# A change to a kernel

A Trainium2 kernel in raw Bass. Each change is traced through the code before it is run; then its result is given, and at the end why.

## The inputs

From the reference program:

~~~python
D_MODEL = 1024
BATCH = 1
SEQ = 512
DEPTH = 1
HEAD_DIM = 64
N_HEADS = 8
N_KV_HEADS = 2
GROUP = N_HEADS // N_KV_HEADS
WINDOW = 128
BLOCK = 128
ATTN_SCALE = HEAD_DIM ** -0.5
ATTN_WIDTH = N_HEADS * HEAD_DIM
KV_WIDTH = N_KV_HEADS * HEAD_DIM
CONV_GROUPS = 8
CONV_WIDTH = CONV_GROUPS * 64
CONV_K = 3
IN_WIDTH = ATTN_WIDTH + 2 * KV_WIDTH + 3 * CONV_WIDTH + 2 * D_MODEL
D_FF = 2816
FFN_CONV_K = 3
NORM_EPS = 1e-5
DEPTH_2 = 2
CHUNK = 64
MIX_WIDTH = D_MODEL
ATT_HEADS = 8
ATT_HEAD_DIM = 64
ATT_WIDTH = ATT_HEADS * ATT_HEAD_DIM
LEFT_CHUNKS = 8
BAND = (LEFT_CHUNKS + 1) * CHUNK
REL_CLIP = 256
RET_HEADS = 4
RET_HEAD_DIM = 128
RET_WIDTH = RET_HEADS * RET_HEAD_DIM
SPLIT_WIDTHS = (ATT_WIDTH, ATT_WIDTH, ATT_WIDTH, ATT_WIDTH,
                RET_WIDTH, RET_WIDTH, RET_WIDTH, RET_WIDTH)
IN_WIDTH_2 = sum(SPLIT_WIDTHS)
EPS = 1e-6
ROPE_BASE = 10000.0
NEG_INF = -1e30
_drawn_inputs = setup_inputs
def setup_inputs(seed=0):
    out = dict(first_inputs(seed))
    for name, value in second_inputs(seed + 1).items():
        if name != "x":
            out[name + "_2"] = value
    return out
def setup_inputs(seed=0):
    import zlib
    import numpy as np
    out = dict(_drawn_inputs(seed))
    spreads = {}
    factors = {'sinks': 7.599, 'ffn_norm': 2.922, 'rel_bias_2': 8.0, 'final_gain_2': 2.867}
    for name, (base, spread) in spreads.items():
        noise = np.random.default_rng([zlib.crc32(name.encode()), seed]).standard_normal(out[name].shape)
        drawn = base * np.exp(spread * noise) if base else spread * noise
        out[name] = __import__('jax').numpy.asarray(drawn.astype(out[name].dtype))
    for name, factor in factors.items():
        out[name] = (out[name] * factor).astype(out[name].dtype)
    return out
~~~

## The kernel

This version passes the check below. Parts that the changes do not touch are left out, as marked.

~~~python
import numpy as np
import concourse.bass as bass
from concourse import mybir
from contextlib import ExitStack
def block_then_hybrid_layers(
    nc, x, mix_norm, w_in, b_in, sinks, conv_w, w_attn_branch, w_conv_branch, w_out, ffn_norm, w_up,
    ffn_conv_w, w_down, final_norm, positions_2, norm_gain_2, w_in_2, w_out_2, rel_rev, final_gain_2,
    const_a, const_d, out,
):
    F32 = mybir.dt.float32
    F32R = mybir.dt.float32r
    I32 = mybir.dt.int32
# ... lines 13 to 17 left out
    class Line(Counter):
# ... lines 19 to 21 left out
        def put(self, ins, after, done, step):
            need = {}
            for tok in flat(after):
                src, val = tok
# ... lines 26 to 30 left out
            self.items.append(([(s.sem, v) for s, v in need.items()], ins, done, step))
            return (done, done.n) if done is not None else None
        def play(self, e):
            for waits, ins, done, step in self.items:
# ... lines 35 to 37 left out
                if done is not None:
                    i.then_inc(done.sem, step)
# ... lines 40 to 48 left out
    with ctx:
        sem = lambda n: ctx.enter_context(nc.semaphore(n))
        PE, DV, AC, PO, SP = (Line(sem("s_" + n)) for n in ("pe", "dve", "act", "pool", "sp"))
# ... lines 52 to 60 left out
        NRAW, NW = 3, 4
        RAW = sb("raw", NRAW * 1024)
        WHI = sb("whi", NW * 1024, F32R)
        WLO = sb("wlo", NW * 1024, F32R)
# ... lines 65 to 88 left out
        XMH, XML, PA, PTA, ZC, ROWS, RX, MASK = pool_plan("a_", [
# ... lines 90 to 92 left out
        _, UB, CB = pool_plan("f_", [("sums", 2048, F32), ("u", 4 * 514, F32), ("c", 4 * 512, F32)])
# ... lines 94 to 97 left out
        SUMS = at("sums", 1024, pool_off)
# ... lines 99 to 102 left out
        RS = at("rs", 512, x1_off + 4 * (4096 + 7 * 512))
# ... lines 104 to 106 left out
        YB = at("yb", 512, pool_off - 4 * 512)
        PS = [ctx.enter_context(nc.psum_tensor(f"ps{i}", [128, 512], F32)) for i in range(8)]
        bank_free = {i: [] for i in range(8)}
        def claim(bank):
            free, bank_free[bank] = bank_free[bank], None
            assert free is not None, bank
            return free
# ... lines 114 to 121 left out
        def f32(ap):
            return ap.bitcast(F32)
        def act(o, i, func=ACT.Copy, scale=1.0, bias=None, accum=None, after=()):
            kw = {"scale": scale}
            if bias is not None:
                kw["bias"] = bias
            if accum is not None:
                kw["accum_out"] = accum
            return AC.put(lambda e: e.activation(o, i, func, **kw), after, AC, 1)
        def tt(o, a, b, op, after=(), on=DV):
            return on.put(lambda e: e.tensor_tensor(o, a, b, op), after, on, 1)
        def stt(o, a, s, b, op0, op1, after=()):
            return DV.put(lambda e: e.scalar_tensor_tensor(o, a, s, b, op0, op1), after, DV, 1)
# ... lines 135 to 138 left out
        def copy(o, a, after=(), on=DV):
            return on.put(lambda e: e.tensor_copy(o, a), after, on, 1)
        def ttr(o, a, b, op0, op1, init, accum, after=()):
            return DV.put(lambda e: e.tensor_tensor_reduce(o, a, b, 1.0, init, op0, op1, accum), after, DV, 1)
        def blocks(o, i, after=()):
            return DV.put(lambda e: e.transpose(o, i), after, DV, 1)
        def add_up(o, i, after=()):
            return DV.put(lambda e: e.tensor_reduce(o, i, mybir.AxisListType.X, ALU.add), after, DV, 1)
        def memset(o, v, after=(), on=PO):
            return on.put(lambda e: e.memset(o, v), after, on, 1)
        def mm(o, l, r, start, stop, after=(), mark=False):
            return PE.put(lambda e: e.matmul(o, l, r, start=start, stop=stop), after, PE if mark else None, 1)
        def tr(o, i, ident, after=(), mark=False):
            return PE.put(lambda e: e.transpose(o, i, ident), after, PE if mark else None, 1)
        def dma(o, i, done, after=()):
# ... lines 154 to 157 left out
        def begin(work):
            n = next(work, None)
            if n is not None:
                later(n, work)
# ... lines 162 to 165 left out
        def hook():
            n_prod[0] += 1
            if n_prod[0] % 8 == 0:
                step()
# ... lines 170 to 172 left out
        def halves_later(hi, lo, src, after, free=()):
# ... lines 174 to 181 left out
            def take(self):
                self.i += 1
                k = self.ids[self.i % len(self.ids)]
                free, self.free[k] = self.free[k], None
                assert free is not None
                return k, self.aps[k], free
# ... lines 188 to 194 left out
        def plan_fm(w, m, k0=0, nk=8, on_pool=False):
            plan.append(([(0, nk, kview(w)[:, k0:k0 + nk, 128 * m:128 * m + 128])], nk, 128, on_pool))
        def plan_tm(w, k0, c0, nk, n):
            plan.append(([(0, nk, kview(w)[:, k0:k0 + nk, c0:c0 + n])], nk, n, False))
        raw_sems = [Counter(sem(f"s_raw{i}")) for i in range(NRAW)]
        class Stream:
# ... lines 201 to 203 left out
            def load(self):
# ... lines 205 to 208 left out
                parts, nk, nc_, _ = plan[i]
                base = 1024 * (i % NRAW)
                for k0, k1, src in parts:
                    dst = RAW[:, base + k0 * nc_:base + k1 * nc_].rearrange("p (k c) -> p k c", c=nc_)
                    self.raw[i] = dma(dst, src, raw_sems[i % NRAW], after=self.lo_read.get(i - NRAW, ()))
            def split(self):
                i = self.n_split
                if i >= len(plan):
                    return
                self.n_split += 1
                parts, nk, nc_, on_pool = plan[i]
                n = nk * nc_
                raw = RAW[:, 1024 * (i % NRAW):1024 * (i % NRAW) + n]
                hi = WHI[:, 1024 * (i % NW):1024 * (i % NW) + n]
                lo = WLO[:, 1024 * (i % NW):1024 * (i % NW) + n]
                free = self.done.get(i - NW, ())
                self.hi[i] = act(hi, raw, after=[self.raw[i], free])
                yield 1
                self.lo[i] = tt(lo, raw, f32(hi), ALU.subtract, after=[self.raw[i], free, self.hi[i]],
                                on=PO if on_pool else DV)
                self.lo_read[i] = self.lo[i]
                self.load()
            def take(self):
                i = self.n_take
                self.n_take += 1
                nk, nc_ = plan[i][1:3]
                b = 1024 * (i % NW)
                v = lambda t: t[:, b:b + nk * nc_].rearrange("p (k c) -> p k c", c=nc_)
                return i, v(WHI), v(WLO)
        W = Stream()
        def product(w, bank, ks, start, stop, last=False, by_k=False):
            i, wh, wl = w
            o = PS[bank][:, :]
            order = [(part, j) for part in range(3) for j in range(len(ks))]
            if by_k:
                order.sort(key=lambda a: a[1])
            for n, (part, j) in enumerate(order):
                kw, x, k = ks[j]
                s, e = start and n == 0, n == len(order) - 1
                l, tl = (wl, W.lo) if part == 2 else (wh, W.hi)
                r, tx = (x.lo, x.tl) if part == 1 else (x.hi, x.th)
                tok = mm(o, l[:, kw, :], r[:, k, :], s, stop and e, after=[tl[i], tx[k], claim(bank) if s else ()],
                         mark=e and (stop or last))
                hook()
            if last:
                W.done[i] = tok
            return tok
        class Feats:
            def __init__(self, hi, lo):
                self.hi = hi[:, :].rearrange("p (k c) -> p k c", c=512)
                self.lo = lo[:, :].rearrange("p (k c) -> p k c", c=512)
# ... lines 260 to 262 left out
        X0, X1, XM = Feats(X0H, X0L), Feats(X1H, X1L), Feats(XMH, XML)
        Hk = lambda k: H[:, 512 * k:512 * k + 512]
        h_tok = {}
        T = Slots([TMP[:, 512 * i:512 * i + 512] for i in range(5)])
        def tiles(a):
            return a.rearrange("p (t c) -> p t c", c=128)
        def rsqrt_of(src, n, scale, eps, after, on=DV, c=None):
            c = cols(3 * n) if c is None else c
            v, y, a = c[:, 0:n], c[:, n:2 * n], c[:, 2 * n:3 * n]
            t = ts(v, src, scale, eps, ALU.mult, ALU.add, after=after, on=on)
            if n == 32:
                t = ts(v[:, 16:32], src[:, 16:32], scale, None, ALU.mult, after=t, on=on)
                t = stt(v[:, 16:32], v[:, 0:16], 1e-6, v[:, 16:32], ALU.mult, ALU.add, after=t)
            t = ts(y.bitcast(I32), v.bitcast(I32), -0.5, 1597463007.0, ALU.mult, ALU.add, after=t, on=on)
            for _ in range(3):
                t = tt(a, y, y, ALU.mult, after=t, on=on)
                if on is DV:
                    t = stt(a, a, -0.5, v, ALU.mult, ALU.mult, after=t)
                    t = stt(y, a, 1.5, y, ALU.add, ALU.mult, after=t)
                else:
                    t = tt(a, a, v, ALU.mult, after=t, on=on)
                    t = ts(a, a, -0.5, 1.5, ALU.mult, ALU.add, after=t, on=on)
                    t = tt(y, a, y, ALU.mult, after=t, on=on)
            return y, t
        diag_free = []
        def make_diag(r, after):
# ... lines 289 to 291 left out
            t = tt(rl, r, rh, ALU.subtract, after=t)
            for i, part in enumerate((rh, rl)):
                d = tiles(DIAG[:, 512 * i:512 * i + 512])
                t = tt(d, IDENT.unsqueeze(1).broadcast_to([128, 4, 128]), part.unsqueeze(2).broadcast_to([128, 4, 128]),
                       ALU.mult, after=[t, diag_free])
            return t
        def spread_rows(dst, tdiag, bank, free=()):
            mm(PS[bank][:, :], ONESR[:, :], DIAG[:, 0:512], True, False, after=[tdiag, t_ones, claim(bank)])
            tp = mm(PS[bank][:, :], ONESR[:, :], DIAG[:, 512:1024], False, True, mark=True)
            diag_free[:] = [tp]
            ta = act(dst, PS[bank][:, :], after=[tp, free])
            bank_free[bank] = [ta]
            return ta
        def token_sums(n, bank):
            turned = blocks(SQ[:, 0:512 * n], SUMS[:, 0:512 * n], after=[sums_tok[i] for i in range(n)])
            part = SUMS[:, 0:16 * n]
            t = add_up(part, SQ[:, 0:512 * n].rearrange("p (j b) -> p j b", b=32), after=turned)
            yield
            o = PS[bank][:, 0:16 * n]
            yield o, mm(o, FOLD[:, :], part, True, True, after=[t, va["fold"], claim(bank)], mark=True)
# ... lines 312 to 339 left out
        for m in range(9):
            if m < 8:
                plan_fm(win, 18 + m)
                plan_fm(win, 26 + m)
            if m:
                c = slice(128 * (m - 1), 128 * m)
                plan.append(([(0, 4, kview(wab)[:, :, c]), (4, 8, kview(wcb)[:, :, c])], 8, 128, False))
        for m in range(8):
            plan_fm(wo, m)
        PARTS = [(0, 6), (6, 14), (14, 22)]
        for a, b in PARTS:
            for j in range(a, b):
                plan_fm(wup, j)
                plan_fm(wup, 22 + j)
            for m in range(8):
# ... lines 355 to 368 stand in the diff
                for m in range(8):
                    plan_fm(wo2, m)
            else:
                for half in range(2):
                    for k0 in range(0, 8, 2):
                        plan_tm(wo2, k0, 512 * half, 2, 512)
        x2 = x[0].rearrange("(t p) c -> p t c", p=128)
        xt = XTM[:, :].rearrange("p (t c) -> p t c", c=1024)
        rows = [ROWS[:, 0:128], ROWS[:, 128:256], ROWS[:, 256:384]]
        t_ones = memset(ONES[:, :], 1.0)
        t_mix = dma(rows[0][0:8, :], mix_norm[0].rearrange("(a b) -> a b", b=128), d_mix)
        t_id = dma(CA[:, 0:128], const_a[:, 0:128], d_id)
        t_x = []
        for c in range(4):
            t_x.append(dma(xt[:, :, 256 * c:256 * c + 256], x2[:, :, 256 * c:256 * c + 256], d_x[c]))
            if c == 0:
                W.load()
        W.load()
# ... lines 387 to 394 left out
        W.load()
# ... lines 396 to 398 left out
        for _ in range(NRAW - 3):
            W.load()
# ... lines 401 to 415 left out
        for _ in range(9):
            mm(PS[7][:, 0:128], ONES[:, :], ONES[:, :], True, True, after=t_ones)
        tv = tr(PS[0][:, 0:8], rows[0][0:8, :], IDENT[0:8, 0:8], after=[t_mix, t_id], mark=True)
        t_mix = copy(COLS[:, 0:8], PS[0][:, 0:8], after=tv)
        bank_free[0] = [t_mix]
        def vectors_to_columns():
            free = claim(7)
            for i, n, c0 in ((1, 82, 8), (2, 128, 90)):
                tv = tr(PS[7][:, c0:c0 + n], rows[i][0:n, :], IDENT[0:n, 0:n], after=[t_rows, t_id, free], mark=True)
            t = copy(COLS[:, 8:218], PS[7][:, 8:218], after=tv)
            bank_free[7] = [t]
# ... lines 427 to 430 left out
        def x_features(k):
            bank = 1 + k % 7
            free = claim(bank)
            for t in range(4):
                tp = tr(PS[bank][:, 128 * t:128 * t + 128], xt[:, t, 128 * k:128 * k + 128], IDENT,
                        after=[t_x[k // 2], t_id, free], mark=t == 3)
            hi, lo = X0.hi[:, k, :], X0.lo[:, k, :]
            X0.th[k] = act(hi, PS[bank][:, :], scale=MIX(k), after=[tp, t_mix])
            X0.tl[k] = stt(lo, PS[bank][:, :], MIX(k), f32(hi), ALU.mult, ALU.subtract, after=[tp, X0.th[k]])
            def rest():
                h_tok[k] = act(Hk(k), PS[bank][:, :], after=[X0.tl[k]])
                bank_free[bank] = [X0.tl[k], h_tok[k]]
            return tp, rest
        rests = {}
        for c in range(4):
            for k in (2 * c, 2 * c + 1):
                t_xtr, rests[k] = x_features(k)
            if c == 0:
                at_once(W.split())
                w0 = W.take()
            if c == 1 or c == 2:
                rests.pop(2 * c - 2)()
            if c >= 2:
                product(w0, 0, X0.ks(2 * c - 4, 2 * c - 2, 2 * c - 4), c == 2, False)
        product(w0, 0, X0.ks(4, 6, 4), False, False)
        tok0 = product(w0, 0, X0.ks(6, 8, 6), False, True, last=True)
        at_once(W.split())
        for k in (4, 6, 7):
            rests.pop(k)()
        at_once(W.split())
        ss = cols(4)
        t_sq = []
        for t in range(4):
            o, s = xt[:, t, :], ss[:, t:t + 1]
            if t % 2:
                t_sq.append(ttr(o, o, o, ALU.mult, ALU.add, 0.0, s, after=[t_xtr]))
            else:
                t_sq.append(act(o, o, ACT.Square, accum=s, after=[t_xtr]))
        t_xdead = [t_xtr, t_sq]
        rb = {}
        class Banks:
            def __init__(self, ids):
                self.ids, self.i = ids, -1
            def next(self):
                self.i += 1
                return self.ids[self.i % len(self.ids)]
        def scaled(bank, tok):
            k, t, free = T.take()
            a = tt(t, PS[bank][:, :], RB[:, :], ALU.mult, after=[tok, rb["rb"], free])
            bank_free[bank] = [a]
            return k, t, a
        def proj(evac):
            bank = banks.next()
            tok = product(W.take(), bank, X0.ks(0, 8), True, True, last=True)
            begin(evac(bank, tok))
            begin(W.split())
        def first_tiles(evacs, between, done=(), wait=0):
            toks = list(done)
            for i, work in enumerate(between):
                if i >= len(done):
                    b = banks.next()
                    toks.append((b, product(W.take(), b, X0.ks(0, 8), True, True, last=True, by_k=not toks)))
                begin(W.split())
                work()
            for (b, t), ev in zip(toks, evacs):
                if wait:
                    later(wait, ev(b, t))
                else:
                    begin(ev(b, t))
# ... lines 500 to 548 left out
        def evac_v(bank, tok):
# ... lines 550 to 559 left out
            src = PS[3][:, :].rearrange("p (b g d) -> p g b d", b=4, g=2)
# ... lines 561 to 580 left out
        def unit_a(g, n):
            c0 = 128 if n == 0 else 0
# ... lines 583 to 596 left out
            _, p_all, pfree = pa.take()
# ... lines 598 to 623 left out
            _, pt, tfree = pta.take()
# ... lines 625 to 662 left out
        def conv_taps(c, z, w, after, free):
            t1 = act(c, z[:, 2:514], scale=w[2], after=[after, free])
            yield 1
            t2 = stt(c, z[:, 1:513], w[1], c, ALU.mult, ALU.add, after=[after, t1])
# ... lines 667 to 707 left out
        banks = Banks([3, 5, 1, 2, 0])
        first_tiles([evac_k, evac_v, evac_q(0)], [norm_a, lambda: None, spread_a], [(0, tok0)])
        banks = Banks([1, 2, 0])
# ... lines 711 to 759 left out
        def evac_gate(j):
            def go(bank, tok):
                k, t, a = scaled(bank, tok)
                yield 1
                kk, th, free = ths.take()
# ... lines 765 to 767 left out
        def merge(m, ba, bc, tok_a, tok_c):
            (ka, tha, t_a), (kc, thc, t_cg) = gates.pop(0), gates.pop(0)
            k1, t1, f1 = T.take()
            k2, t2, f2 = T.take()
# ... lines 772 to 787 left out
        for m in range(9):
# ... lines 789 to 791 left out
            if m == 1:
                banks = Banks([0, 1, 2, 3, 4, 5, 6])
# ... lines 794 to 823 left out
        def out_tiles(nk, late, gain, scales, group):
            ws = [W.take() for _ in range(group)]
            bs = [banks.next() for _ in range(group)]
            for m, (w, b) in enumerate(zip(ws, bs)):
                product(w, b, X1.ks(0, nk - late), True, False, by_k=m == 0)
            for m in range(8):
# ... lines 830 to 832 left out
                else:
                    w, b = W.take(), banks.next()
                    tok = product(w, b, X1.ks(0, nk), True, True, last=True, by_k=m == 0)
                begin(new_h(m, b, tok, gain, scales))
                begin(W.split())
        out_tiles(8, 0, FFN, [None], 0)
        def norm_steps(eps, n=1, wait=1):
            st = {}
            def go():
                sums = token_sums(n, 7)
                next(sums)
                yield wait
                o, tok = next(sums)
                r, t = rsqrt_of(o, 16 * n, 1.0 / 1024, eps, tok, c=NRM[:, 0:48 * n])
                bank_free[7] = [t]
# ... lines 848 to 852 left out
            return st, [lambda: begin(go()), lambda: None]
# ... lines 854 to 858 left out
        def evac_up(f, slot):
            def go(bank, tok):
                ku, u, fu = ub.take()
                a = tt(u[:, 2:514], PS[bank][:, :], RB[:, :], ALU.mult, after=[tok, rb["rb"], fu])
                bank_free[bank] = [a]
# ... lines 864 to 867 left out
                if f < 22:
                    yield 1
                    kt, th, ft = T.take()
                    t1 = act(th, c, ACT.Tanh, scale=0.5, after=[tc, ft])
                    yield 1
                    t2 = stt(c, th, 1.0, c, ALU.add, ALU.mult, after=[t1, tc])
                    T.free[kt] = [t2]
                    ff[f] = (kc, c, t2)
                else:
# ... lines 877 to 879 left out
                    t3 = tt(c, g, c, ALU.mult, after=[tc, tg])
                    cb.free[kg] = [t3]
                    yield 1
                    X1.th[slot], X1.tl[slot] = yield from halves_later(
                        X1.hi[:, slot, :], X1.lo[:, slot, :], c, t3, down_done[0])
                    cb.free[kc] = [X1.th[slot], X1.tl[slot]]
            return go
        for pi, (a, b) in enumerate(PARTS):
            evs = []
            for j in range(a, b):
                evs += [evac_up(j, j - a), evac_up(22 + j, j - a)]
            if pi == 0:
                first_tiles(evs[:2], norm_steps(1e-5)[1])
                evs = evs[2:]
                rot["dec"] = dma(DEC[:, :], const_d, d_dec, after=rot["turns"])
            for ev in evs:
# ... lines 896 to 898 left out
            down_done[0] = [W.done[W.n_take - 1]]
# ... lines 900 to 913 left out
        HT = nc.dram_tensor("h_turned", (1024, 512), F32).ap()
        pd_free, spot_free = [[]], [[], []]
        SPOT = [nc.dram_tensor(f"turned_{i}", (128, 1280), F32).ap() for i in range(2)]
        def layer_b(l):
            nonlocal banks
            tok_k, tok_q, tok_v, tok_s2, bias_of = {}, {}, {}, {}, {}
            X1.th.clear()
            X1.tl.clear()
            slot_free, q_read, v_read = {s: [] for s in range(4, 8)}, {}, {}
            banks = Banks([0, 1, 2])
            def load_bias(i):
                k, o, free = ms.take()
                src = bass.AP(tensor=rel_rev.tensor, offset=rel_rev.offset + (8 * l + i) * 640, ap=[[1, 128], [1, 512]])
                t = dma(o, src, d_m[k], after=free)
                a = ts(o[:, 0:448], o[:, 0:448], -1.0, None, ALU.mult, after=t, on=PO)
                bias_of[i] = k, o, [a, tt(o[:, 448:512], AHEAD, o[:, 448:512], ALU.subtract, after=[t, t_c], on=PO)]
            ms.free[1] = [ms.free[1], W.done[W.n_take - 1]]
# ... lines 931 to 933 left out
            def views(s):
                z = sets[s % 2]
                f = lambda a, n: z[:, a:a + n]
                if s < 4:
                    return {"kh": [f(0, 512), f(512, 512)], "kl": [f(1024, 512), f(1536, 512)],
                            "q": [f(2048, 512), f(2560, 512)]}
                return {"kh": f(0, 512), "kl": f(512, 512), "qh": f(1024, 512), "ql": f(1536, 512)}
            def v_at(j, t):
                if j == 3:
                    z = SETS[:, 0:6144].rearrange("p (s c) -> p s c", c=3072)
                    return z[:, :, 2048 + 256 * t:2304 + 256 * t]
                z = X1H[:, 2048:4096] if j == 1 else SETS[:, 6144:8192]
                return z[:, 512 * t:512 * t + 512].rearrange("p (s c) -> p s c", c=256)
            def ev_k(s):
                def go(bank, tok):
                    k, t, a = scaled(bank, tok)
                    yield 1
                    v = views(s)
                    tok_k[s] = yield from double_k(v["kh"], v["kl"], t, None, a, qk_free[s % 2])
                    T.free[k] = tok_k[s]
                return go
            def ev_q(s):
                def go(bank, tok):
                    k, t, free = T.take()
                    a = stt(backwards(t), tiles(PS[bank][:, :]), -0.125, tiles(RB[:, :]), ALU.mult, ALU.mult,
                            after=[tok, rb["rb"], free])
                    bank_free[bank] = [a]
                    yield 1
                    tok_q[s] = yield from stack_q(views(s)["q"], t, None, a, qk_free[s % 2])
# ... lines 963 to 1008 stand in the diff
                    yield 1
                    k2, th, f2 = T.take()
                    t1 = act(th, t, ACT.Tanh, scale=0.5, after=[a, f2])
                    yield 1
                    k3, s2, f3 = s2s.take()
                    t2 = stt(s2, th, 1.0, t, ALU.add, ALU.mult, after=[a, t1, f3])
                    tok_s2[s] = k3, s2, t2
                    T.free[k], T.free[k2] = [t2], [t2]
                return go
            rc_tok = [None]
            def ev_r(s, hi, lo, store):
                def go(bank, tok):
                    k1, ta, f1 = T.take()
                    k2, tb, f2 = T.take()
                    o = PS[bank]
                    t1 = tt(ta, o[:, :], RC[:, :], ALU.mult, after=[tok, rc_tok[0], f1])
                    t2 = tt(tb[0:64], o[64:128, :], RS[64:128, :], ALU.mult, after=[tok, rc_tok[0], f2])
                    t3 = tt(tb[64:128], o[0:64, :], RS[0:64, :], ALU.mult, after=[tok])
                    bank_free[bank] = [t3]
                    t4 = tt(ta, ta, tb, ALU.add, after=[t1, t3], on=PO)
                    T.free[k2] = [t4]
                    yield 2
                    v = views(s)
                    store[s] = yield from halves_later(v[hi], v[lo], ta, t4, qk_free[s % 2])
                    T.free[k1] = list(store[s])
                return go
            def head(i, rest=1):
# ... lines 1036 to 1038 left out
                def score(t, o, free):
                    qs = v["q"][e][:, 128 * t:128 * t + 128]
                    n = 128 * (t + 1)
                    mm(o, qs, v["kh"][e][:, 0:n], True, False, after=[tok_k[s][e], tok_q[s][e], free])
                    return mm(o, qs, v["kl"][e][:, 0:n], False, True, mark=True)
                outs = {3: PS[3][:, :], 0: PS[4][:, 0:128], 2: PS[4][:, 128:512], 1: PS[6][:, 0:256]}
                tps = {3: score(3, outs[3], claim(3))}
                free = claim(4)
                score(0, outs[0], free)
                tps[0] = tps[2] = score(2, outs[2], free)
                tps[1] = score(1, outs[1], claim(6))
                if e == 1:
                    qk_free[s % 2] = q_read[s] = [tps[1]]
# ... lines 1052 to 1055 left out
                kp, pb, pfree = hps.take()
                p = {t: pb[:, PO_T[t]:PO_T[t] + 128 * (t + 1)] for t in range(4)}
# ... lines 1058 to 1060 left out
                def soft(t, tok):
                    return act(p[t], p[t], ACT.Exp, scale=-1.0, bias=mn[:, t:t + 1], accum=rs[:, t:t + 1], after=tok)
                tm = {t: biased(t, tps[t]) for t in (3, 0, 2, 1)}
                bank_free[3], bank_free[4], bank_free[6] = [tm[3]], [tm[2]], [tm[1]]
                ms.free[km] = [tm[1]]
                if km == 1:
                    slot_free[4].append(tm[1])
# ... lines 1068 to 1074 left out
                t_p = {t: act(p[t], p[t], scale=rd[:, t:t + 1], after=t_rd) for t in range(4)}
# ... lines 1076 to 1078 left out
                for t, k0, k1, x0, x1, dx in ((0, 0, 1, 0, 1, 1), (1, 0, 2, 1, 5, 3), (2, 0, 2, 2, 6, 3), (2, 2, 3, 7, 8, 1),
                                              (3, 0, 2, 3, 7, 3), (3, 2, 4, 8, 10, 1)):
                    tb = blocks(pd[:, x0:x1:dx, :, :], p[t][:, 128 * k0:128 * k1].rearrange("p (k i c) -> p k i c", i=4, c=32),
# ... lines 1082 to 1094 left out
                _, pt, tfree = ptbs.take()
                hi, lo = pt[:, 0:1280], pt[:, 1280:2560]
                th = act(hi, px, after=[t_px, tfree])
                yield 1
                tl = tt(lo, px, f32(hi), ALU.subtract, after=[t_px, th, tfree])
                pxs.free[kx] = [th, tl]
                yield 1
                o, free = PS[7], claim(7)
                by_q = lambda a, x0, x1: a.rearrange("p (q x) -> p q x", q=4)[:, :, 32 * x0:32 * x1]
                for kt in range(4):
                    vk = v_at(s // 2, kt)[:, s % 2, 128 * e:128 * e + 128]
                    x0, x1 = AT_K[kt], AT_K[kt] + 4 - kt
                    mm(by_q(o[:, :], kt, 4), vk, by_q(hi, x0, x1), kt == 0, False, after=[tok_v[s // 2], th, free])
                    tp = mm(by_q(o[:, :], kt, 4), vk, by_q(lo, x0, x1), False, kt == 3, after=tl, mark=kt == 3)
                ptbs.free[0] = [tp]
                if e == 1:
                    v_read[s] = [tp]
                    if s in (2, 3):
                        for free in slot_free.values():
                            free.append(tp)
# ... lines 1115 to 1118 left out
                if e == 0:
                    _, _, yfree = ybs.take()
# ... lines 1121 to 1125 left out
                t2 = tt(y, q4(o[r, :]), q4(t[r, :]), ALU.add, after=[t1, yfree])
                bank_free[7] = [t2]
                T.free[k] = [t2]
                if e == 1:
                    k3, s2, ts2 = tok_s2[s]
                    k, t, free = T.take()
                    t3 = tt(t, YB[:, :], s2, ALU.mult, after=[t2, ts2, free])
                    ybs.free[0] = [t3]
                    s2s.free[k3] = [t3]
                    yield 1
                    X1.th[s], X1.tl[s] = yield from halves_later(X1.hi[:, s, :], X1.lo[:, s, :], t, t3)
                    T.free[k] = [X1.th[s], X1.tl[s]]
            def h_final(k):
                t = tt(Hk(k), Hk(k), RB2[:, :], ALU.mult, after=[rb["rb2"], h_read[k]], on=PO)
                h_tok[k] = ts(Hk(k), Hk(k), FIN(k), None, ALU.mult, after=t, on=PO)
                slot_free[5].append(t)
# ... lines 1142 to 1145 left out
            y_half, rk_tok, rq_tok = {}, {}, {}
            def ret(i):
                s = 4 + i
                v = views(s)
                def score(kt, bank, c0, free):
                    n = 512 - 128 * kt
                    o = PS[bank][:, c0:c0 + n]
                    kk, q = slice(128 * kt, 128 * kt + 128), slice(128 * kt, 512)
                    mm(o, v["kh"][:, kk], v["qh"][:, q], True, False, after=[rk_tok[s], rq_tok[s], free])
                    mm(o, v["kh"][:, kk], v["ql"][:, q], False, False)
                    return o, mm(o, v["kl"][:, kk], v["qh"][:, q], False, True, mark=True)
                def decay(kt, o, tp):
                    a0, n = PT_K[kt], 512 - 128 * kt
                    return tt(pb[:, a0:a0 + n], o, DEC[:, 512 * i:512 * i + n], ALU.mult, after=[tp, rot["dec"], pfree])
                o0, tp0 = score(0, 3, 0, claim(3))
# ... lines 1161 to 1166 stand in the diff
                bank_free[3] = [t0]
# ... lines 1168 to 1187 stand in the diff
                    o = PS[3 + t // 2][:, 256 * (t % 2):256 * (t % 2) + 256]
                    for kt in range(t + 1):
                        c = PT_K[kt] + 128 * (t - kt)
                        mm(o, hi[:, c:c + 128], v_at(s // 2, kt)[:, s % 2, :], kt == 0, False, after=[th, tl, tok_v[s // 2], free[t // 2]])
                        tp = mm(o[:, 0:128], lo[:, c:c + 128], v_at(s // 2, kt)[:, s % 2, 0:128], False, kt == t, mark=kt == t)
                    ends.append(tp)
                ptbs.free[0] = [tp]
                qk_free[s % 2] = [tp]
                yield 1
                part = lambda a: a.rearrange("p (t c) -> p t c", c=256)
                both = [part(PS[3 + h][:, :]) for h in range(2)]
                ob = [tiles(pb[:, 256 * h:256 * h + 256]) for h in range(2)]
                tmp = [tiles(pb[:, 512 + 256 * h:768 + 256 * h]) for h in range(2)]
                t1 = [act(tmp[h], both[h][:, :, 128:256], after=[ends[2 * h + 1], th, tl]) for h in range(2)]
                yield 1
                t2 = [tt(ob[h], both[h][:, :, 0:128], tmp[h], ALU.add, after=[t1[h], tl]) for h in range(2)]
                bank_free[3], bank_free[4] = [t2[0]], [t2[1]]
                yield 1
                sc = cols(4)
# ... lines 1207 to 1213 stand in the diff
                yield 1
                free = claim(7)
                for t in range(4):
                    tp = tr(PS[7][:, 128 * t:128 * t + 128], ob[t // 2][:, t % 2, :], IDENT, after=[t5[t], free], mark=t == 3)
                rps.free[kp] = [tp]
                yield 1
                while s not in tok_s2:
                    yield 1
                k3, s2, ts2 = tok_s2[s]
                k, t, free = T.take()
                t3 = tt(t, PS[7][:, :], s2, ALU.mult, after=[tp, ts2, free])
                bank_free[7] = [t3]
                s2s.free[k3] = [t3]
                yield 1
                X1.th[s], X1.tl[s] = yield from halves_later(X1.hi[:, s, :], X1.lo[:, s, :], t, t3,
                                                             slot_free[s])
                T.free[k] = [X1.th[s], X1.tl[s]]
            def h_turn(k):
                pd = PD[:, 512 * (k % 2):512 * (k % 2) + 512]
                t = blocks(pd.rearrange("p (i t c) -> p i t c", i=4, t=4),
                           Hk(k).rearrange("p (t i c) -> p i t c", t=4, i=4), after=[h_tok[k], pd_free[0], turn_free[k % 2]])
                turn_free[k % 2] = [dma(HT[128 * k:128 * k + 128, :], pd, d_ht[k % 2], after=t)]
                h_read[k].append(t)
                yield
            def h_back(i):
                src = HT.rearrange("(x j) (i c) -> i j x c", x=32, i=4)[i]
                h_back_tok.append(dma(H[32 * i:32 * i + 32, :].rearrange("p (x c) -> p x c", c=128), src, d_hb,
                                      after=[turn_free, [h_read[k] for k in range(8)]]))
# ... lines 1242 to 1257 stand in the diff
                    at_step(49 + 3 * k, h_final(k))
            else:
                for k in range(8):
                    at_step(63 + 2 * k, h_turn(k))
                for i in range(4):
                    at_step(81 + 2 * i, h_back(i))
            n_prod[0] = 0
            banks = Banks([0, 1, 2, 5])
            first_tiles(evs[:2], steps)
            for n, ev in enumerate(evs[2:]):
                if n == 1:
                    banks = Banks([0, 1, 2])
                    a1 = tt(RC[:, :], ROT[:, 0:512], RB[:, :], ALU.mult, after=[rb["rb"], rot["tok"]], on=PO)
                    rc_tok[0] = [a1, tt(RS[:, :], ROT[:, 512:1024], RB[:, :], ALU.mult, after=[rb["rb"]], on=PO)]
                if isinstance(ev, int):
# ... lines 1273 to 1277 left out
        banks = Banks([0, 1, 2, 6])
        out_tiles(8, 1, lambda m: NG2(m), [None], 4)
        tok_s2 = layer_b(1)
        t_gain = dma(GAIN[:, :], bass.AP(tensor=final_gain_2.tensor, offset=final_gain_2.offset,
                                         ap=[[0, 128], [1, 1024]]), d_gain, after=[W.done[W.n_take - 1]])
# ... lines 1283 to 1287 left out
        def out_half(t, bank, tok):
            o = ob[:, t, 0:512]
            a = stt(small(o), small(PS[bank][:, :]), 0.5, hv[:, 0:16, t, :], ALU.mult, ALU.add, after=[tok, h_back_tok])
# ... lines 1291 to 1293 left out
            bank_free[bank] = [a]
            o_tok[t] = b
        def out_mm(bank, t, k, kk, w, start, stop, mark, a=0, b=512):
            i, wh, wl = w
            xh, xl = X1.hi[:, k, 128 * t:128 * t + 128], X1.lo[:, k, 128 * t:128 * t + 128]
            mm(PS[bank][:, 0:b - a], xh, wh[:, kk, a:b], start, False, after=[W.hi[i], X1.th[k], claim(bank) if start else ()])
            hook()
            mm(PS[bank][:, 0:b - a], xh, wl[:, kk, a:b], False, False, after=[W.lo[i]])
            hook()
            tok = mm(PS[bank][:, 0:b - a], xl, wh[:, kk, a:b], False, stop, after=[X1.tl[k]], mark=mark)
            hook()
            return tok
        b0 = [0, 1, 2, 6]
        for kb in range(4):
            w = W.take()
            for kk in range(2):
                k = 2 * kb + kk
                for t in range(4):
                    tok = out_mm(b0[t], t, k, kk, w, k == 0, k == 7, k == 7 or (kk == 1 and t == 3))
                    if k == 7:
                        out_half(t, b0[t], tok)
            W.done[w[0]] = tok
            begin(W.split())
        ws = [W.take() for _ in range(4)]
        def out_part(t, a, b, bank):
            c0, n = 512, b - a
            for k in range(8):
                tok = out_mm(bank, t, k, k % 2, ws[k // 2], k == 0, k == 7, k == 7, a - c0, b - c0)
            o = ob[:, t, a:b]
            x_ = stt(small(o), small(PS[bank][:, 0:n]), 0.5, hv[:, a // 32:b // 32, t, :], ALU.mult, ALU.add, after=tok)
            bank_free[bank] = [x_]
# ... lines 1325 to 1330 left out
        tg = [tt(o, o, GAIN[:, 0:512], ALU.mult, after=[o_tok[3], t_gain], on=PO)]
        for t in range(4):
            parts = [(512, 1024)] if t < 3 else [(512, 768), (768, 1024)]
            sm = cols(1)
            tsm = ts(sm, so[:, t:t + 1], 1.0 / 1024, 1e-6, ALU.mult, ALU.add, after=o_tok[t])
            for i, (a, b) in enumerate(parts):
                sq, y = out_part(t, a, b, (3 + t + i) % 8)
                if b < 1024:
                    s2 = cols(1)
                    tsm = stt(s2, sq, 1.0 / 1024, sm, ALU.mult, ALU.add, after=[tsm, y])
                    sm = s2
                    o = ob[:, t, a:b]
                    tg.append(tt(o, o, GAIN[:, a:b], ALU.mult, after=[y, t_gain]))
            c = cols(3)
            v, r, a = c[:, 0:1], c[:, 1:2], c[:, 2:3]
            tr_ = act(r, sq, ACT.Sqrt, scale=1.0 / 1024, bias=sm, after=[tsm, y])
            tv = stt(v, sq, 1.0 / 1024, sm, ALU.mult, ALU.add, after=[tsm, y])
            tr_ = DV.put(lambda e, r=r: e.reciprocal(r, r), tr_, DV, 1)
            tr_ = tt(a, r, r, ALU.mult, after=tr_)
            tr_ = stt(a, a, -0.5, v, ALU.mult, ALU.mult, after=[tr_, tv])
            tr_ = stt(r, a, 1.5, r, ALU.add, ALU.mult, after=tr_)
            if t < 3:
                for a in (0, 512):
                    o = ob[:, t, a:a + 512]
                    tf = stt(o, o, r, GAIN[:, a:a + 512], ALU.mult, ALU.mult, after=[tr_, t_gain])
                t_done = dma(out[0][128 * t:128 * t + 128, :], ob[:, t, :], d_out, after=tf)
            else:
                tf = act(ob[:, t, 0:512], ob[:, t, 0:512], scale=r, after=[tr_, tg])
                t_done = dma(out[0][128 * t:128 * t + 128, 0:512], ob[:, t, 0:512], d_out, after=tf)
                o = ob[:, t, 512:768]
                tf = ts(o, o, r, None, ALU.mult, after=[tr_, tg])
                o = ob[:, t, 768:1024]
                tf = stt(o, o, r, GAIN[:, 768:1024], ALU.mult, ALU.mult, after=[tr_, t_gain])
                t_done = dma(out[0][128 * t:128 * t + 128, 512:1024], ob[:, t, 512:1024], d_out, after=tf)
        assert W.n_take == len(plan) and not agenda
        with nc.Block() as block:
            @block.sync
            def _(e):
# ... lines 1369 to 1371 left out
            def _(e):
                AC.play(e)
            @block.vector
            def _(e):
                DV.play(e)
            @block.gpsimd
            def _(e):
                PO.play(e)
            @block.tensor
            def _(e):
# ... lines 1382 to 1400 left out
def kernel(**inputs):
# ... lines 1402 to 1405 left out
    def give(name, a):
        arrays[f"in_{name}_dram"] = a
        args.append(nc.dram_tensor(f"in_{name}_dram", a.shape, mybir.dt.from_np(a.dtype), kind="ExternalInput").ap())
# ... lines 1409 to 1417 left out
    args.append(nc.dram_tensor("out_0_dram", (1, 512, 1024), mybir.dt.float32, kind="ExternalOutput").ap())
# ... lines 1419 to 1421 left out
~~~

## The check

Each version is built for the chip and then run in the instruction-level simulator with its race detector on. The run must end, and the outputs must be finite and agree with the reference within bounds. A version can fail by a data race, a semaphore race, a deadlock, NaN or inf, wrong values, a read of memory that it has not written, or a refusal by the build. The simulator fills memory that was never written with NaN and refuses most reads of bytes that still belong to an earlier tile.

## Change 1, to the kernel above

~~~diff
--- before.py
+++ after.py
@@ -355,14 +355,14 @@
                 plan_fm(wdn, m, a, b - a)
         for l in range(2):
             wi2, wo2 = w_in_2[l], w_out_2[l]
-            order = [4, 0, "v", 12, 5, 1, 13, 6, 2, "v", 14, 7, 3, 15]
-            order += [20, 16, "v", 21, 17, "v", 22, 18, 28, 23, 19, 29, 30, 31]
-            v_cols = iter([1024, 1280, 3072, 3328])
+            order = [4, 0, 5, "v", 1, 12, 6, 2, 13, 7, 3, 14, 15]
+            order += [20, 16, 21, "v", 17, 22, 18, 28, 23, 19, 29, 30, 31]
+            v_cols = iter([1024, 3072])
             for m in order:
                 if m == "v":
                     c0 = next(v_cols)
-                    plan_tm(wi2, 0, c0, 4, 256)
-                    plan_tm(wi2, 4, c0, 4, 256)
+                    for k0 in range(0, 8, 2):
+                        plan_tm(wi2, k0, c0, 2, 512)
                 else:
                     plan_fm(wi2, m)
             if l == 0:
@@ -963,46 +963,44 @@
                     T.free[k] = tok_q[s]
                 return go
             def project_v(j):
-                ws, bs = [W.take() for _ in range(2)], [banks.next() for _ in range(2)]
-                free = [[], (), [v_read.get(s) for s in (0, 1)], [q_read.get(s) for s in (2, 3)]][j]
+                bs = [banks.next(), banks.next(), 5 + j, banks.next()]
+                frees = [[], []] if j == 0 else [[v_read[s] for s in (0, 1)], [q_read[s] for s in (2, 3)]]
                 r, tr_ = st["r"]
-                def evac(bank, ts_, tok):
-                    n, parts = 64 if j < 2 else 128, []
-                    for t in ts_:
-                        src, v = PS[bank][:, 256 * (t % 2):256 * (t % 2) + 256], v_at(j, t)
-                        if j < 2:
+                n = 64 + 64 * j
+                def evac(t, tok):
+                    bank, parts = bs[t], []
+                    for half in range(2):
+                        v = v_at(2 * j + half, t)
+                        if j == 0:
                             v = v.rearrange("p s (e c) -> p (s e) c", c=128)
-                        parts.append((v[:, :, 0:n], v[:, :, n:2 * n], src.rearrange("p (h c) -> p h c", c=n), r[:, t:t + 1]))
-                    for hi, _, src, rt in parts:
-                        th = act(hi, src, scale=rt, after=[tok, tr_, free])
+                        src = PS[bank][:, 256 * half:256 * half + 256].rearrange("p (h c) -> p h c", c=n)
+                        parts.append((half, v[:, :, 0:n], v[:, :, n:2 * n], src))
+                    th = [act(hi, src, scale=r[:, t:t + 1], after=[tok, tr_, frees[half]]) for half, hi, _, src in parts]
                     yield 1
-                    for hi, lo, src, rt in parts:
-                        tl = stt(lo, src, rt, f32(hi), ALU.mult, ALU.subtract, after=[tok, tr_, th, free])
+                    tl = [stt(lo, src, r[:, t:t + 1], f32(hi), ALU.mult, ALU.subtract, after=[tok, tr_, th, frees[half]])
+                          for half, hi, lo, src in parts]
                     bank_free[bank] = [th, tl]
-                    tok_v.setdefault(j, []).extend([th, tl])
-                n = 0
-                for t in range(4):
-                    b = bs[t // 2]
-                    o = PS[b][:, 256 * (t % 2):256 * (t % 2) + 256]
-                    for part in range(3):
-                        for k in range(8):
-                            i, wh, wl = ws[k // 4]
-                            x, tx = (X0.lo, X0.tl) if part == 1 else (X0.hi, X0.th)
-                            w, tw = (wl, W.lo) if part == 2 else (wh, W.hi)
-                            first, end = (part, k) == (0, 0), (part, k) == (2, 7)
-                            tok = mm(o, x[:, k, 128 * t:128 * t + 128], w[:, k % 4, :], first, end,
-                                     after=[tx[k], tw[i], claim(b) if first and t % 2 == 0 else ()],
-                                     mark=end or (part, k) == (2, 3))
-                            if (part, k, t) == (2, 3, 3):
-                                W.done[ws[0][0]] = tok
-                            n += 1
-                            if n % 2 == 0:
-                                hook()
-                    if t % 2:
-                        begin(evac(b, (t - 1, t), tok))
-                W.done[ws[1][0]] = tok
-                begin(W.split())
-                begin(W.split())
+                    for half in range(2):
+                        tok_v.setdefault(2 * j + half, []).extend([th[half], tl[half]])
+                for kb in range(4):
+                    i, wh, wl = W.take()
+                    for t in range(4):
+                        for kk in range(2):
+                            k = 2 * kb + kk
+                            xh, xl = (x[:, k, 128 * t:128 * t + 128] for x in (X0.hi, X0.lo))
+                            first, end = k == 0, k == 7
+                            mm(PS[bs[t]][:, :], xh, wh[:, kk, :], first, False,
+                               after=[X0.th[k], W.hi[i], claim(bs[t]) if first else ()])
+                            hook()
+                            mm(PS[bs[t]][:, :], xh, wl[:, kk, :], False, False, after=[W.lo[i]])
+                            hook()
+                            tok = mm(PS[bs[t]][:, :], xl, wh[:, kk, :], False, end, after=[X0.tl[k]],
+                                     mark=end or (kk == 1 and t == 3))
+                            hook()
+                        if kb == 3:
+                            begin(evac(t, tok))
+                    W.done[i] = tok
+                    begin(W.split())
             def ev_g(s):
                 def go(bank, tok):
                     k, t, a = scaled(bank, tok)
@@ -1161,6 +1159,7 @@
                 free = claim(4)
                 o1, _ = score(1, 4, 0, free)
                 o3, tp3 = score(3, 4, 384, free)
+                o2, tp2 = score(2, 5, 0, claim(5))
                 yield 1
                 kp, pb, pfree = rps.take()
                 t0 = decay(0, o0, tp0)
@@ -1168,20 +1167,16 @@
                 t1 = decay(1, o1, tp3)
                 t3 = decay(3, o3, tp3)
                 bank_free[4] = [t3]
-                o2, tp2 = score(2, 5, 0, claim(5))
+                t2 = decay(2, o2, tp2)
+                bank_free[5] = [t2]
                 yield 1
                 _, pt, tfree = ptbs.take()
                 hi, lo = pt[:, 0:1280], pt[:, 1280:2560]
-                t2 = decay(2, o2, tp2)
-                bank_free[5] = [t2]
-                th = [act(hi[:, 0:512], pb[:, 0:512], after=[t0, tfree]),
-                      act(hi[:, 512:1024], pb[:, 512:1024], after=[t3, tfree])]
-                yield 1
-                th.append(act(hi[:, 1024:1280], pb[:, 1024:1280], after=[t2, tfree]))
+                cuts = ((0, 512), (512, 1280))
+                th = [act(hi[:, a:b], pb[:, a:b], after=[(t0, t2)[j], tfree]) for j, (a, b) in enumerate(cuts)]
+                yield 1
                 tl = [tt(lo[:, a:b], pb[:, a:b], f32(hi[:, a:b]), ALU.subtract, after=[th[j], tfree])
-                      for j, (a, b) in enumerate(((0, 512), (512, 1024)))]
-                yield 1
-                tl.append(tt(lo[:, 1024:1280], pb[:, 1024:1280], f32(hi[:, 1024:1280]), ALU.subtract, after=[th[2], tfree]))
+                      for j, (a, b) in enumerate(cuts)]
                 yield 1
                 ends, free = [], [claim(3), claim(4)]
                 for t in range(4):
@@ -1207,7 +1202,7 @@
                 for t in range(4):
                     t3 = act(tmp[t // 2][:, t % 2, :], ob[t // 2][:, t % 2, :], ACT.Square, accum=sc[:, t:t + 1],
                              after=t2[t // 2])
-                rr, t4 = rsqrt_of(sc, 4, 1.0 / 128, 1e-6, t3, on=PO)
+                rr, t4 = rsqrt_of(sc, 4, 1.0 / 128, 1e-6, t3)
                 yield 3
                 t5 = [act(ob[t // 2][:, t % 2, :], ob[t // 2][:, t % 2, :], scale=rr[:, t:t + 1], after=t4)
                       for t in range(4)]
@@ -1242,16 +1237,16 @@
                 yield
             start = step_no[0]
             at_step = lambda n, work: agenda.setdefault(start + n, []).append(work)
-            at_step(13 - l, head(0, 1))
-            for i in range(1, 8):
-                at_step(13 - l + 6 * i if i == 0 else 12 + 6 * i, head(i))
-            evs = []
-            for s in range(4):
-                evs += [ev_k(s), ev_q(s)] + [s // 2] * (s % 2 == 0) + [ev_g(s)]
-            for s in range(4, 8):
-                evs += [ev_r(s, "kh", "kl", rk_tok), ev_r(s, "qh", "ql", rq_tok)]
-                evs += [[2], [3], [ev_g(4)], [ev_g(5), ev_g(6), ev_g(7)]][s - 4]
-            for i, n in enumerate((66, 74, 82, 91)):
+            for i, n in enumerate((13 - l, 20, 27, 32, 37, 42, 48, 54)):
+                at_step(n, head(i))
+            att = [(ev_k, 0), (ev_q, 0), (ev_k, 1), 0, (ev_q, 1), (ev_g, 0), (ev_k, 2), (ev_q, 2), (ev_g, 1), (ev_k, 3), (ev_q, 3),
+                   (ev_g, 2), (ev_g, 3)]
+            rk = lambda s: ev_r(s, "kh", "kl", rk_tok)
+            rq = lambda s: ev_r(s, "qh", "ql", rq_tok)
+            att += [(rk, 4), (rq, 4), (rk, 5), 1, (rq, 5), (rk, 6), (rq, 6), (ev_g, 4), (rk, 7), (rq, 7), (ev_g, 5), (ev_g, 6),
+                    (ev_g, 7)]
+            evs = [e if isinstance(e, int) else e[0](e[1]) for e in att]
+            for i, n in enumerate((66, 76, 84, 92)):
                 at_step(n - 1, a_step_later(ret(i)))
             if l == 0:
                 for k in range(8):
~~~

### Trace

1. The hunks, in order.
 - Plan: `order` rearranged. `v_cols` drops from four columns of 256 to two of 512 (1024, 3072). Each "v" now plans four `plan_tm(wi2, k0, c0, 2, 512)` tiles.
 - `project_v(j)`: rewritten for j = 0, 1. It uses four banks `[next, next, 5 + j, next]`, fills two V groups per call, and calls `hook()` per matmul. `frees`, `tok_v` and `W.done` are recast.
 - `ret`: `score(2, 5, ...)` and `decay(2, ...)` move earlier, `th`/`tl` go from three pieces to two, and one `yield 1` goes.
 - `rsqrt_of(sc, 4, ...)` moves from GpSimd to VectorE.
 - Schedule: new head steps, new `att` list, ret steps 66, 76, 84, 92.

2. Does the plan match the takes? The plan reads 4, 0, 5, v, 1, 12, 6, 2, 13, 7, 3, 14, 15. `att` reads k0, q0, k1, V, q1, g0, k2, q2, g1, k3, q3, g2, g3. The second half, 20 16 21 v 17 22 18 28 23 19 29 30 31, matches rk4 rq4 rk5 V rq5 rk6 rq6 g4 rk7 rq7 g5 g6 g7. A tile of 2 × 512 is 1024 elements, one RAW slot. Columns 1024:1536 and 3072:3584 are the two V blocks. Matched.

3. Weight slots: does any release come early? `W.done[i] = tok` takes the matmul with kb's last k at t = 3, and `mark=end or (kk == 1 and t == 3)` gives it a token for every kb. At kb = 3 it has `end`. The Trainium skill's TensorE page says matmuls complete in program order, so that token covers the earlier readers of the slot. Closed.

4. Accumulation: each bank gets `first` once (k = 0, the xh·wh matmul, full 512 columns) and `end` at k = 7. The four groups lie in four banks, so no start flag clears another group's bits.

5. Banks of V0. First tiles take 0 and 1, k1 takes 2; at n = 1 `Banks([0, 1, 2])` restarts, so `bs = [0, 1, 5, 2]`. All were released when `scaled` ran on `begin`. The next user is q1 on bank 0: `evac(0)` begins 18 hooks before V's end, and steps fall 16 and 8 hooks before the end and at it, so its second half sets `bank_free[0]` in time. V1 uses bank 6. Head 7 claims it at step 54 and sets `bank_free[6]` beside `biased`; V1 claims it just after step 58. The yields on 1052-1055 are left out; nothing printed contradicts it.

6. V memory. Group 0 goes to SETS 6144:8192, group 1 to X1H 2048:4096, now earlier and with no `free`. Could old down-projection reads of X1H be live? The V matmuls wait on `X0.th[7]`, which follows the last product over X1, so they are ordered through data. V1 looks up `v_read[0]`, `v_read[1]`, `q_read[2]`, `q_read[3]`. With 24 hooks per product (3 steps) and 96 per V (12 steps), V1 starts after 15 × 3 + 12 = 57 steps. Head 7 sets `q_read[3]` around 54, so the keys exist. Group 3 uses columns 2048:3072 of each set, the q region, guarded by `q_read`.

7. V0 and head 0. V0 spans steps 9 to 21 and head 0 starts at 13 (12 in layer 1). Its value product needs `tok_v[0]` filled, about ten steps on. The left-out yields decide that; not judged.

8. `ret` arithmetic. Decays write 0:512, then the pieces up to 1024, then 1024:1280. `cuts` waits t0 for 0:512 and t2 for 512:1280. t2 is the last on VectorE's counted semaphore, so it covers t1 and t3. `rsqrt_of` on VectorE uses its stt branch and every operation waits on `t`. The operands are SBUF columns, legal there. Closed.

9. Does `ret(0)` see all of group 2's tokens? V1 starts at hook 456 (57 × 8) and ends at hook 552 (69 × 8). The final matmul, kb = 3, t = 3, calls `hook()`, which fires step 69; only afterwards does `begin(evac(3, tok))` run. That evac issues its two ScalarE writes, yields 1, and does the VectorE `lo` writes and `tok_v.setdefault(...).extend(...)` at its next step, 70.

10. The ret side. `at_step(n - 1, a_step_later(ret(i)))` with n = 66 reads as a start at step 66. The yields now are: scores at 66, decays at 67, `th` at 68, `tl` at 69, value matmuls at 70. Before the change there were five yields, so the matmuls stood one step later, and group 2 was projected in steps 54 to 60.

11. Which comes first at step 70? The ret generator is put on step 70's agenda while step 69 runs; `evac(3)` is put there after that step returns. With a list appended by `setdefault(...).append`, as `at_step` shows, ret precedes. `step`, `later` and `a_step_later` are left out; this assumes the plain reading, where the step number advances first and the list runs in order.

12. Consequence. `after=[th, tl, tok_v[s // 2], free[t // 2]]` is flattened at `put`, so it records tokens for t = 0, 1, 2 only. `evac(2)` began six hooks before the end and finished at step 69. For t = 3, kt = 3 the matmul reads `v_at(2, 3)`, SETS 7680:8192, both hi and lo. The ScalarE hi write and the not yet queued VectorE lo write for t = 3 have no token in that wait.

13. Does another wait cover them? `tl` of ret is a VectorE token from step 69, before the stt of step 70. `th` is a ScalarE token from step 68; the hi write follows step 69. `free` names older bank releases. The stt waits on `frees` for old V readers, not on this matmul. The Trainium skill says engines run in parallel and meet only through semaphores, so PE may read these bytes before or during the write. The pair is unordered in both layers.

14. The later rets have room: rq5 ends at 72 against 76, rq6 at 78 against 84, rq7 at 87 against 92, all after V1.

15. Forecast: the plan, banks, weight slots and decay pieces hold. The t = 3 V block of group 2, read by `ret(0)` before its writer's tokens are recorded, is the fault expected first, as an unordered SBUF access. What remains uncertain is the hidden agenda helpers; a step counted one later would close it.

Verdict before the run: it fails with a data race (chance of passing: 42 in 100).

### Result

The version failed with a data race.

~~~text
RaceCondition: Single-core race (core 0)
READ(b_sets_79) without proper synchronization with prior op WRITE(b_sets_79) which is Activation instruction #558, but this READ is only synchronized with Activation instructions through #557.
Prior Instruction I-1914 : ACT Activation wait:S[s_pe]>=252 out=[dt.float32r@b_sets_79_set+7680:[[8192, 128], [256, 2], [1, 128]]] in=[dt.float32@ps2_set:[[512, 128], [1, 256]], 0, dt.float32@stat_63_set+27:[[272, 128], [1, 1]], 0] func=ActivationFunctionType.Copy  update:S[s_act]++1
Current Instruction I-10096 :  PE Matmult out=[dt.float32@ps4_set+256:[[512, 128], [1, 256]]] in=[dt.float32r@b_sets_79_set+7680:[[8192, 128], [1, 256]], dt.float32r@b_pt_81_set+896:[[2560, 128], [1, 128]]] start_tensor_calc=False stop_tensor_calc=False tile_size=(128, 128) tile_position=(0, 0) 
~~~

## Trying a fix

Trace steps 9 to 12 found it: I-1914, ACT #558, writes `b_sets` +7680 from `ps2`, the t = 3 `hi` of group 2; I-10096 reads it into `ps4`+256, synchronized only through #557. Both value products need all eight `tok_v` tokens, so each should wait before claiming banks.

~~~diff
--- before.py
+++ after.py
@@ -1098,4 +1098,6 @@
                 pxs.free[kx] = [th, tl]
                 yield 1
+                while len(tok_v.get(s // 2, ())) < 8:
+                    yield 1
                 o, free = PS[7], claim(7)
                 by_q = lambda a, x0, x1: a.rearrange("p (q x) -> p q x", q=4)[:, :, 32 * x0:32 * x1]
@@ -1179,4 +1181,6 @@
                       for j, (a, b) in enumerate(cuts)]
                 yield 1
+                while len(tok_v.get(s // 2, ())) < 8:
+                    yield 1
                 ends, free = [], [claim(3), claim(4)]
                 for t in range(4):
~~~

Four evacuations add two tokens each per group, so a length of eight means every `hi` and `lo` write is queued and named in the wait. `ret(0)` likely slips one step, which the ten-step gap to `ret(1)` should absorb, and `qk_free` is still set before `rk` 6 ends. The guard in `head` changes nothing if its tokens are complete. The risk left is a later bank or slot collision, or another race hidden by this one. Chance of passing: 80 in 100.

The patched version passed the check.

The run confirms that no race remains in the simulator; the patched version was not run on a chip. The guard in `ret` cures the fault, since the value matmuls are queued only once the eight tokens are in their list. By the printed count, which rests on the left-out agenda helpers, it moves the value matmuls of `ret(0)` one step later. The guard in `head` was not tested alone, so its need is not proven.

## Why change 1 failed

The rule is the message's: a read must be synchronized with the prior write. The architecture page of the Trainium skill says engines meet only through semaphores and unsynced access is a real hazard, so a chip can read stale V (not run). Before the change only the schedule protected these lines: the evacuations of group 2 had listed their tokens steps before `ret(0)` queued its matmuls.

The trace in hindsight. The forecast was right, by the right cause; steps 9 to 13 decided it.

Two details were wrong, neither of which bears on the verdict. Step 5 says that `scaled` released all of V0's banks; bank 1 is q0's, released by the `stt` in `ev_q`, and bank 5 was taken by none of the three products before V0. Step 12 gives the matmul's read as SETS 7680:8192; with `[:, s % 2, :]` and s = 4 it is 7680:7936.

Step 11 assumed how `step`, `later` and `a_step_later` work; the race agrees with that reading. Steps 5 and 6 rested on left-out lines; the patched version ran with no bank 6 or X1H fault in the simulator. The patched version's pass does not by itself settle step 7's question about head 0, because that version also guards `head`. Step 13's "in both layers" follows from the printed step counts, which are the same for `ret(0)` in both; the message itself names one pair.

To carry over. Where waits are taken from a token list when an instruction is queued, as with `tok_v` here, and a change moves producer or consumer, count the steps until the last producer has added its tokens, including order within one step, or hold the consumer until the list is complete, as the patch does, unless another wait already orders the pair.
